# A change to a kernel

A Trainium2 kernel in Tile. Each change is traced through the code before it is run; then its result is given, and at the end why.

## The inputs

From the reference program:

~~~python
D_MODEL = 2048
BATCH = 1
SEQ = 1024
DEPTH = 1
HEAD_DIM = 128
N_Q_HEADS = 8
N_KV_HEADS = 2
GQA_GROUP = N_Q_HEADS // N_KV_HEADS
ATTN_WIDTH = N_Q_HEADS * HEAD_DIM
KV_WIDTH = N_KV_HEADS * HEAD_DIM
WINDOW = 128
BLOCK = 128
SPAN = BLOCK + 2 * WINDOW
N_BUCKETS = 32
MAX_DISTANCE = 128
POOL_SIZES = (2, 4, 8, 16)
N_POOL_GROUPS = len(POOL_SIZES)
POOL_WIDTH = D_MODEL // 2
POOL_GROUP_WIDTH = POOL_WIDTH // N_POOL_GROUPS
SPLIT_WIDTHS = (ATTN_WIDTH, KV_WIDTH, KV_WIDTH, ATTN_WIDTH, POOL_WIDTH, POOL_WIDTH)
SPLIT_POINTS = tuple(int(s) for s in np.cumsum(SPLIT_WIDTHS)[:-1])
IN_WIDTH = int(sum(SPLIT_WIDTHS))
N_BRANCHES = 2
EPS = 1e-6
NEG_INF = -1e30
kernel_name = "hybrid_swa_pool_gated_encoder"
_drawn_inputs = setup_inputs
def setup_inputs(seed: int = 0) -> dict:
    key = jax.random.key(seed)
    ks = jax.random.split(key, 18)
    D = D_MODEL
    nrm = lambda k, shape, s: jax.random.normal(k, shape, jnp.float32) * s
    return {
        "x": nrm(ks[0], (BATCH, SEQ, D), 1.0),
        "c": nrm(ks[1], (BATCH, D), 1.0),
        "rel_bias_table": nrm(ks[2], (N_BUCKETS, N_Q_HEADS), 0.5),
        "w_ada": nrm(ks[3], (DEPTH, D, 3 * D), 0.1 * D ** -0.5),
        "b_ada": nrm(ks[4], (DEPTH, 3 * D), 0.02),
        "pre_norm_g": 1.0 + nrm(ks[5], (DEPTH, D), 0.05),
        "post_norm_g": 1.0 + nrm(ks[6], (DEPTH, D), 0.05),
        "w_in": nrm(ks[7], (DEPTH, D, IN_WIDTH), D ** -0.5),
        "attn_sink": nrm(ks[8], (DEPTH, N_Q_HEADS), 0.5),
        "w_pool_group": nrm(ks[9], (DEPTH, N_POOL_GROUPS, POOL_GROUP_WIDTH, POOL_GROUP_WIDTH),
                            POOL_GROUP_WIDTH ** -0.5),
        "pool_scale": 1.0 + nrm(ks[10], (DEPTH, POOL_WIDTH), 0.1),
        "w_branch_attn": nrm(ks[11], (DEPTH, ATTN_WIDTH, D), ATTN_WIDTH ** -0.5),
        "w_branch_pool": nrm(ks[12], (DEPTH, POOL_WIDTH, D), POOL_WIDTH ** -0.5),
        "w_merge": nrm(ks[13], (DEPTH, D, N_BRANCHES * D), D ** -0.5),
        "b_merge": nrm(ks[14], (DEPTH, N_BRANCHES * D), 0.02),
        "w_out": nrm(ks[15], (DEPTH, D, D), D ** -0.5),
    }
def setup_inputs(seed=0):
    import zlib
    import numpy as np
    out = dict(_drawn_inputs(seed))
    spreads = {}
    factors = {'rel_bias_table': 8.0,
     'b_ada': 2.788,
     'pre_norm_g': 8.0,
     'post_norm_g': 8.0,
     'attn_sink': 8.0,
     'pool_scale': 8.0,
     'w_branch_attn': 5.722,
     'b_merge': 37.48}
    for name, (base, spread) in spreads.items():
        noise = np.random.default_rng([zlib.crc32(name.encode()), seed]).standard_normal(out[name].shape)
        drawn = base * np.exp(spread * noise) if base else spread * noise
        out[name] = __import__('jax').numpy.asarray(drawn.astype(out[name].dtype))
    for name, factor in factors.items():
        out[name] = (out[name] * factor).astype(out[name].dtype)
    return out
~~~

## The kernel

This version passes the check below. Parts that the changes do not touch are left out, as marked.

~~~python
import math
from collections import deque
from functools import partial
from contextlib import ExitStack, contextmanager
import numpy as np
import concourse.bass as bass
import concourse.tile as tile
from concourse import mybir
from concourse.masks import make_identity
from concourse._compat import with_exitstack
F32 = mybir.dt.float32
F32R = mybir.dt.float32r
AF = mybir.ActivationFunctionType
ALU = mybir.AluOpType
AX = mybir.AxisListType
PSUM = bass.MemoryType.PSUM
DRAM = bass.MemoryType.DRAM
P = 128
S = 1024
D = 2048
KT = D // P
NH = 8
# ... lines 23 to 25 left out
LINE = 512
# ... lines 27 to 32 left out
SEEDED = ("z0", "z1")
MOVING = ("B11", "T3", "T2", "B21", "T4", "T1", "B22")
@with_exitstack
def encoder_layer(ctx: ExitStack, tc: tile.TileContext, x, c, table, w_ada, b_ada, pre_g,
# ... lines 37 to 43 left out
    def pool(name, bufs=1, **kw):
        return tc.tile_pool(name=name, bufs=bufs, reuse_waits="tile", **kw)
    const = ctx.enter_context(pool("const"))
    big = ctx.enter_context(pool("big", 56))
    wp = ctx.enter_context(pool("wpool"))
    dram = ctx.enter_context(tc.tile_pool(name="dram", bufs=1, space=DRAM))
    psum = ctx.enter_context(tc.tile_pool(name="psum", bufs=4, space=PSUM))
    cnt, pairs_ = [0], [0]
    def uid(s):
        cnt[0] += 1
        return f"{s}_{cnt[0]}"
# ... lines 55 to 57 left out
        return big.tile(list(shape), dt, tag="big", name=uid(name))
    def f32(ap):
        return ap.bitcast(F32)
    def keep(ins):
        return tc.keep_in_program_order(ins)
    def split(hi, lo, src, pin=False):
# ... lines 64 to 68 left out
    def add(o, a, b, eng=None):
# ... lines 70 to 73 left out
    store = nc.sync.dma_start
    ident = const.tile([P, P], F32, name="ident")
# ... lines 76 to 79 left out
    cols = const.tile([P, 104], F32, name="cols")
# ... lines 81 to 88 left out
    line_d = dram.tile([NH, LINE], F32, name="line_d")
# ... lines 90 to 110 left out
    def fill_op(op, js, h1, h2, t2, now=3):
        def b11(j):
            put(op, "B11", j, h1[j][0])
            sub(h1[j][0], t2[j], h1[j][0])
        def b21(j):
            put(op, "B21", j, h2[j][0])
            sub(h2[j][0], h2[j][0], t2[j])
        groups = [b11] + [lambda j, n=n, s=s: put(op, n, j, s(j)) for n, s in
                          (("T3", lambda j: h1[j][0]), ("T2", lambda j: t2[j]))] + [b21] + \
            [lambda j, n=n, s=s: put(op, n, j, s(j)) for n, s in
             (("T4", lambda j: h2[j][0]), ("T1", lambda j: h1[j][1]), ("B22", lambda j: h2[j][1]))]
        def fill():
            for j in js:
                groups[0](j)
            groups.pop(0)
        for _ in range(now):
            fill()
        fills.extend([fill] * len(groups))
    def load_raws(w, n0, rows, js, pin=False):
# ... lines 130 to 139 left out
    def rows_apart(w, js, kh):
        r0 = (kh * len(js) + js[0]) * P
        return w[r0:r0 + len(js) * P].rearrange("(k p) n -> p k n", p=P)
    def rows_in_turn(part):
        def rows(w, js, kh):
            r0 = (part * 8 + 2 * js[0]) * P
            return w[r0:r0 + 2 * len(js) * P].rearrange("(k h p) n -> h p k n", h=2, p=P)[kh]
        return rows
    def load_parts(ev, part):
        parts = {}
        for blk in ("22", "21", "11", "12"):
            parts[blk] = ev.tile([P, 512], F32, tag="ev", name=uid("part"))
            load(parts[blk], part(blk))
        return parts
    def strassen(w, n0, rows, js, op, ev, finish, part=None, raws=None, given=(), bias=None, factor=None, ahead=False):
        nj = len(js)
        raws = raws or load_raws(w, n0, rows, js)
        a11, a21, a12, a22 = (raws[kh][:, :, nt * P:(nt + 1) * P] for kh in range(2) for nt in range(2))
        parts = load_parts(ev, part) if callable(part) else part
# ... lines 159 to 169 left out
        def new(name):
            return ev.tile([P, 512], F32, tag="ev", name=uid(name))
        def read(name, blk, ps):
            t = new(name)
            if bias and name == "u2":
                nc.scalar.activation(t, ps, AF.Identity, bias=bias[blk])
                add(t, t, parts[blk])
                return t
            if part is None or name == "u2":
                nc.scalar.activation(t, ps, AF.Copy)
# ... lines 180 to 182 left out
            elif part is not None:
                add(t, ps, parts[blk])
            return t
        def add_all(t, ps, blk):
            nc.vector.scalar_tensor_tensor(t, ps, bias[blk], parts[blk], op0=ALU.add, op1=ALU.add)
# ... lines 188 to 195 left out
        def first_weights():
# ... lines 197 to 203 left out
            add(a21, a21, a22)
            sub(a11, a21, a11)
            yield prep(a11)
        def times(blk):
            if bias:
                nc.vector.tensor_tensor(parts[blk], parts[blk], factor[:, int(blk[1]) - 1], ALU.mult)
        wts = first_weights()
        pairs_[0] += 1
        bx, bz, bv = bank("mm", "X"), bank(SEEDED[pairs_[0] % 2], "Z"), bank("mm", "V")
# ... lines 213 to 215 left out
        nc.scalar.activation(bz, bx, AF.Copy)
# ... lines 217 to 235 left out
        nc.scalar.activation(u4, bz, AF.Copy)
        add(p7, p7, u4)
# ... lines 238 to 243 left out
    def block(d, n0):
        def at(blk):
            r0 = n0 + (P if blk[0] == "2" else 0)
            s0 = 512 if blk[1] == "2" else 0
            return d[r0:r0 + P, s0:s0 + 512]
        return at
    def to_dram(dst, gate=False):
        def finish(blk, ps, addend, res):
            if ps is not None and addend is None:
                nc.scalar.activation(res, ps, AF.Copy)
            elif ps is not None:
                add(res, ps, addend)
            if gate:
                nc.scalar.activation(res, res, AF.Silu)
            store(dst(blk), res)
        return finish
    late, fills = [], deque()
    def flush():
        if late:
            next(late.pop())
# ... lines 264 to 276 left out
        late.append(gen)
    def weight_of(n0):
        return (w_in, n0) if n0 < NIN else (w_merge, n0 - NIN)
    mid = ExitStack()
    xa = mid.enter_context(pool("xa", 5))
    xa2 = mid.enter_context(pool("xa2"))
    ramp = ExitStack()
    rp = ramp.enter_context(pool("ramp"))
    ev_ctx = ExitStack()
# ... lines 286 to 298 stand in the diff
    ones = xa2.tile([P, P], F32, name="ones")
    nc.gpsimd.memset(ones, 1.0)
    b1 = xa2.tile([P, 4], F32, name="b1")
    shz = xa2.tile([P, 4, 32], F32, name="shz")
# ... lines 303 to 325 stand in the diff
        for q in qs:
            xts[si, q] = slot("xt", F32)
            keep(load(xts[si, q], x[si * P:(si + 1) * P, q * 512:(q + 1) * 512]))
    def fetch_halves(h):
        for si in range(4):
            if h == 0:
                xts[si, 0] = slot("xt", F32)
            keep(load(xts[si, 0][:, h * 256:(h + 1) * 256], x[si * P:(si + 1) * P, h * 256:(h + 1) * 256]))
    def claim_turned(ks):
        for k in ks:
            for s in range(2):
                if k % 4 == 3:
                    xT[k, s] = rp.tile([P, 512], F32, name=f"xT{k}_{s}")
# ... lines 339 to 342 left out
    def square_of(si, q, by_vector, to=None):
        xt = xts[si, q]
        to = xt if to is None else to
        if by_vector:
            keep(nc.vector.scalar_tensor_tensor(to, xt, 1.0, xt, op0=ALU.mult, op1=ALU.mult,
                                                accum_out=ssq_x[:, si, q:q + 1]))
        else:
            keep(nc.scalar.activation(to, xt, AF.Square, accum_out=ssq_x[:, si, q:q + 1]))
# ... lines 351 to 357 left out
    held = {(i, nt): xa.tile([P, 2, 512], F32, tag="xa", name=uid("held")) for i in range(2) for nt in "12"}
    def factors():
        t = ep.tile([P, 2, NB], F32, name="rms")
        keep(nc.vector.tensor_reduce(t[:, 0], ssq_x, op=ALU.add, axis=AX.X))
        keep(nc.scalar.activation(t[:, 1], t[:, 0], AF.Sqrt, bias=eps_t, scale=1.0 / D))
        keep(nc.vector.reciprocal(rstd, t[:, 1]))
    diags = []
    def factor_diagonals():
        for s in range(2):
            diags.append(ev.tile([P, 512], F32, tag="ev", name=uid("diag")))
            for m in range(4):
                at, factor = diags[s][:, m * P:(m + 1) * P], rstd[:, 4 * s + m:4 * s + m + 1]
                if m % 2:
                    keep(nc.scalar.activation(at, ident, AF.Copy, scale=factor))
                else:
                    keep(nc.vector.tensor_scalar(at, ident, factor, None, op0=ALU.mult))
    def spread_factors():
        for s, tag in enumerate(SEEDED):
            ps = bank(tag, "RB")
            keep(nc.tensor.matmul(ps, ones, diags[s], start=True, stop=True))
            keep(nc.scalar.activation(rb[:, s], ps, AF.Copy))
    def scale_row(si):
        keep(nc.scalar.activation(xts[si, 1], xts[si, 1], AF.Copy, scale=rstd[:, si:si + 1]))
    def turn_part(s, ks, tags):
        for k, tag in zip(ks, tags):
            tbanks[s, k] = bank(tag, "XT")
        for m in range(4):
            for k in ks:
                keep(nc.tensor.transpose(tbanks[s, k][:, m * P:(m + 1) * P],
                                         xts[4 * s + m, k // 4][:, k % 4 * P:(k % 4 + 1) * P], ident))
    def take_turned(s, k, by_vector):
        if by_vector:
            keep(nc.vector.tensor_copy(xT[k, s], tbanks[s, k]))
        else:
            keep(nc.scalar.activation(xT[k, s], tbanks[s, k], AF.Copy))
    def ada_tile(j, q):
        at = xa.tile([P, 2, 4, P], F32, tag="xa", name=uid("ada"))
        for kk in range(2):
            r0 = (2 * q + kk) * P
            keep(load(at[:, kk].rearrange("p (g h) n -> p g (h n)", g=2),
                      w_ada[r0:r0 + P, 0:2 * D].rearrange("p (g n) -> p g n", g=2)[:, :, j * 256:(j + 1) * 256]))
        return at
# ... lines 400 to 410 stand in the diff
            if q == 0:
                st_["pv"] = bank("at", "GEMV")
            pv = st_["pv"][:, 0:n * P]
            for kc in range(4 * q, 4 * q + 4):
                g = kc % 4 * 32
                keep(nc.tensor.matmul(pv[g:g + 32, :], vec[:, kc, :], tile_of(kc), start=kc < 4,
                                      stop=kc >= kcs - 4, tile_position=(0, g)))
            if 4 * q + 4 == kcs:
                st_["acc"] = xa2.tile([P, 4, P], F32, tag="acc", name=uid("acc"), bufs=2)
                keep(nc.scalar.activation(st_["acc"][:, 0:n], pv.rearrange("p (g n) -> p g n", g=n), AF.Copy))
        return [partial(step, q) for q in range(kcs // 4)] + [lambda: then(sum_columns(st_["acc"], n))]
    def scale_columns(j, pm):
        for kh in range(2):
            k = 2 * j + kh
            keep(nc.vector.tensor_scalar(modc[:, 1, kh, j:j + 1], pm[:, kh:kh + 1], b1[:, k:k + 1],
                                         cols[:, 48 + k:49 + k], op0=ALU.add, op1=ALU.mult))
    def shift_columns(pm):
        keep(nc.vector.tensor_tensor(modc[:, 0, :, 0:2], pm.rearrange("p (j h) -> p h j", h=2),
                                     cols[:, 16:20].rearrange("p (j h) -> p h j", h=2), ALU.add))
        keep(nc.vector.tensor_copy(shz[:, :, 0].rearrange("p (j h) -> p h j", h=2), modc[:, 0, :, 0:2]))
    def fetch_scales(j):
        tiles = []
        for m in range(KT // 2):
            tiles.append(slot("ada", F32, (P, 2, 256)))
            keep(load(tiles[m], w_ada[2 * m * P:(2 * m + 2) * P, D + j * 256:D + (j + 1) * 256]
# ... lines 436 to 443 left out
    def mod_columns(j, pm):
        tc.keep_in_program_order(nc.vector.tensor_tensor(
            modc[:, :, :, j], pm.rearrange("p (g h) -> p g h", g=2),
            cols[:, 16:48].rearrange("p (g k) -> p g k", g=2)[:, :, 2 * j:2 * j + 2], ALU.add))
        keep(nc.vector.scalar_tensor_tensor(modc[:, 1, :, j], modc[:, 1, :, j], 1.0,
                                            cols[:, 48 + 2 * j:50 + 2 * j], op0=ALU.add, op1=ALU.mult))
    def ada_slots(j, kcs=range(KT)):
        tiles = []
        for kc in kcs:
            tiles.append(slot("ada", F32, (P, 4, P)))
            load(tiles[-1].rearrange("p (g h) n -> p g (h n)", g=2),
                 w_ada[kc * P:(kc + 1) * P, 0:2 * D].rearrange("p (g n) -> p g n", g=2)
                 [:, :, j * 256:(j + 1) * 256])
        return tiles
    def modulation(j, tile_of, pin=False, apart=False):
        st_ = {}
        def step(q, between=None):
# ... lines 461 to 463 left out
            for kc in range(4 * q, 4 * q + 4):
                g = kc % 4 * 32
                ins = nc.tensor.matmul(pv[g:g + 32, :], scz[:, kc, :], tile_of(kc), start=kc < 4,
                                       stop=kc >= 12, tile_position=(0, g))
                if pin:
                    tc.keep_in_program_order(ins)
            if q == 3:
                acc = xa2.tile([P, 4, P], F32, tag="acc", name=uid("acc"), bufs=2)
                tc.keep_in_program_order(
                    nc.scalar.activation(acc, pv.rearrange("p (g n) -> p g n", g=4), AF.Copy))
                if between:
                    between()
                st_["acc"] = acc
                if not apart:
                    columns()
        def columns():
            mod_columns(j, sum_columns(st_["acc"]))
        return [partial(step, q) for q in range(4)] + [columns]
    def weigh(acc, t, kc):
        if kc == 0:
            ins = nc.vector.tensor_scalar(acc, t, sc[:, 0:1], None, op0=ALU.mult)
        else:
            ins = nc.vector.scalar_tensor_tensor(acc, t, sc[:, kc:kc + 1], acc,
                                                 op0=ALU.mult, op1=ALU.add)
        tc.keep_in_program_order(ins)
    def ada_sums(j):
        st_ = {}
        def load_(q):
            st_[q] = xa.tile([P, 2, 4, P], F32, tag="xa", name=uid("ada"))
            for kk in range(2):
                r0 = (2 * q + kk) * P
                keep(load(st_[q][:, kk].rearrange("p (g h) n -> p g (h n)", g=2),
                          w_ada[r0:r0 + P, 0:2 * D].rearrange("p (g n) -> p g n", g=2)
                          [:, :, j * 256:(j + 1) * 256]))
        def sum_(q):
            if q == 0:
                if j == 6:
                    accs["both"] = gp.tile([P, 1024], F32, tag="acc", name=uid("acc"), bufs=2)
                accs[j] = (xa2.tile([P, 512], F32, tag="acc", name=uid("acc"), bufs=2) if j < 6 else
                           accs["both"][:, (j - 6) * 512:(j - 5) * 512])
            at = st_.pop(q)
# ... lines 505 to 507 left out
    def modulate(eng, t, k, to=None):
        j, kh = k // 2, k % 2
        if eng is nc.scalar:
            return eng.activation(t if to is None else to, t, AF.Identity, scale=modc[:, 1, kh, j:j + 1], bias=modc[:, 0, kh, j:j + 1])
        return eng.tensor_scalar(t, t, modc[:, 1, kh, j:j + 1], modc[:, 0, kh, j:j + 1],
                                 op0=ALU.mult, op1=ALU.add)
    op = new_op()
    PAIRS = (NIN + 2 * D) // 256
# ... lines 516 to 537 left out
        for name, src in (("T3", b11), ("T4", b21), ("T1", b12), ("B22", b22)):
            put(op, name, j, src)
    right = {}
    def raw_operands(j, s, turned=False):
        for kh, name in enumerate(("B11", "B21") if s == 0 else ("B12", "B22")):
# ... lines 543 to 545 left out
            keep(nc.scalar.activation(hi, src, AF.Copy, scale=a))
            keep(nc.vector.scalar_tensor_tensor(lo, src, a, f32(hi), op0=ALU.mult, op1=ALU.subtract))
    def block_of(j, kh, s):
        return xT[2 * j + kh, s]
    def scale_turned(kh, s):
        for j in range(2):
            keep(nc.vector.scalar_tensor_tensor(block_of(j, kh, s), block_of(j, kh, s), modc[:, 1, kh, j:j + 1],
                                                rb[:, s], op0=ALU.mult, op1=ALU.mult))
# ... lines 554 to 556 left out
    def sums_unshifted():
# ... lines 558 to 561 left out
        for j in range(2):
            keep(nc.scalar.activation(op["T1"][j][0], block_of(j, 0, 1), AF.Copy))
# ... lines 564 to 570 left out
    def sums_over():
        for j in range(2):
            keep(sub(block_of(j, 0, 1), block_of(j, 1, 0), t2[j]))
            keep(nc.scalar.activation(op["T4"][j][0], block_of(j, 0, 1), AF.Copy))
# ... lines 575 to 578 left out
    def put_shifted(name, src_of, shift_of):
        for j in range(2):
            keep(nc.scalar.activation(op[name][j][0], src_of(j), AF.Identity, bias=shift_of(j)))
        for j in range(2):
            hi, lo = op[name][j]
            keep(nc.vector.scalar_tensor_tensor(lo, src_of(j), shift_of(j), f32(hi), op0=ALU.add, op1=ALU.subtract))
# ... lines 585 to 590 left out
    A = range(AHEAD_PAIRS)
    bias_of = {}
    def ramp_gen(js, i, parts, last, **kw):
        w, n0 = weight_of(RAMP_ORDER[i])
        dst = block(part_d, RAMP_ORDER[i]) if last else block(ramp_d[i], 0)
        return strassen(w, n0, rows_in_turn(0), js, op, ev, to_dram(dst), parts, raws.pop(0), ahead=True, **kw)
# ... lines 597 to 605 left out
    pc = bank(SEEDED[1], "pc")
    keep(nc.tensor.transpose(pc[:, 0:16], crow, ident[0:16, 0:16]))
# ... lines 608 to 637 left out
    def wide_weights(i, j, by_vector=False):
        hi, lo = (wp.tile([P, 2, 256], F32R, tag=t, name=uid(t), bufs=4) for t in ("whi", "wlo"))
        src = wide[i // 2, j][:, :, i % 2 * 256:i % 2 * 256 + 256]
        weights0[i, j] = hi, lo
        if by_vector:
            keep(nc.vector.tensor_copy(hi, src))
        else:
            keep(nc.scalar.activation(hi, src, AF.Copy))
        return partial(low_weights, lo, src, hi)
# ... lines 647 to 649 left out
    def plain_block(i, blk, j, tag=None, part=range(6)):
        nt, s = int(blk[0]) - 1, int(blk[1]) - 1
        whi, wlo = weights0[i, j]
        mov = (op["B11"][j], op["B21"][j]) if s == 0 else (right[j], op["B22"][j])
        if tag:
            opened[i, blk] = bank(tag, "PB")
        for n in part:
            kh, w, m = ((0, whi, 0), (1, whi, 0), (0, wlo, 0), (1, wlo, 0), (0, whi, 1), (1, whi, 1))[n]
            keep(nc.tensor.matmul(opened[i, blk], w[:, kh, nt * P:(nt + 1) * P], mov[kh][m], start=j == n == 0,
                                  stop=j == 1 and n == 5, skip_group_check=True))
    def hold(i, blk):
        keep(nc.scalar.activation(held[i, blk[0]][:, int(blk[1]) - 1], opened.pop((i, blk)), AF.Copy))
    def store_held():
        for (i, nt), t in held.items():
            r0 = (int(nt) - 1) * P
            keep(store(ramp_d[i][r0:r0 + P, :], t.rearrange("p a n -> p (a n)")))
    def put_by(i, blk):
        t = ev.tile([P, 512], F32, tag="ev", name=uid("c"))
        keep(nc.scalar.activation(t, opened.pop((i, blk)), AF.Copy))
        nc.gpsimd.dma_start(block(ramp_d[i], 0)(blk), t)
    def warm(n):
        b = bank("at", "WARM")
        for _ in range(n):
            keep(nc.tensor.matmul(b[:, 0:P], ident, ident, start=True, stop=True))
# ... lines 674 to 686 left out
    def turn_next(tags, by_vector=False):
        s, ks = rounds.popleft()
        turn_part(s, ks, tags)
        return [partial(take_turned, s, k, by_vector) for k in ks]
    def whole_block(i, blk):
        plain_block(i, blk, 0, "sc" if blk[1] == "1" else "mm")
        plain_block(i, blk, 1)
    g = row_sums(scz, scales[0], partial(scale_columns, 0), 2)
    g[0]()
    g[1]()
# ... lines 697 to 713 stand in the diff
    raw_operands(0, 1, True)
    for k in range(2):
        take_turned(1, k, k == 1)
    PAIR = (("12", "mm"), ("22", "mm"))
    for blk, tag in PAIR:
        plain_block(0, blk, 0, tag, range(2))
    for blk, _ in PAIR:
        plain_block(0, blk, 0, None, range(2, 6))
    turn_part(1, (2, 3), ("at", "at"))
    turn_part(0, (2, 3), SEEDED)
    for n in (1, 0):
        for k in (2, 3):
            take_turned(n, k, k == 3)
    wide_weights(1, 0)()
    for si in range(2):
        square_of(si, 0, si % 2 == 1)
# ... lines 730 to 735 stand in the diff
    raw_operands(1, 1)
# ... lines 737 to 743 stand in the diff
    plain_block(0, "11", 1)
    hold(0, "11")
    plain_block(0, "21", 1)
    hold(0, "21")
    norm_row(1)
    plain_block(0, "12", 1)
    hold(0, "12")
    wide_weights(2, 0)()
    norm_row(2)
    plain_block(0, "22", 1)
    hold(0, "22")
    plain_block(1, "11", 1)
    hold(1, "11")
    norm_row(3)
    plain_block(1, "21", 1)
    hold(1, "21")
    wide_weights(2, 1)()
# ... lines 761 to 779 left out
    low = [wide_weights(3, j) for j in range(2)]
# ... lines 781 to 783 left out
    for step in low:
# ... lines 785 to 809 left out
    keep(add(*(raws[0][kh][:, :, nt * P:(nt + 1) * P] for kh, nt in ((0, 1), (0, 1), (1, 1)))))
    keep(sub(*(raws[0][0][:, :, nt * P:(nt + 1) * P] for nt in (0, 1, 0))))
    dif = xa2.tile([P, 2], F32, name="dif")
# ... lines 813 to 831 left out
    late_sums = {5: group2[:1], 7: group2[1:4], 8: group2[4:], 17: group3[:4], 19: group3[4:],
                 11: (fetch_lines,), 24: (bias_rows,),
                 26: (lambda: keep(nc.vector.tensor_scalar(nsink_t, sink_t, -1.0, None, op0=ALU.mult)),)}
    side = deque((lambda n=n: [step() for step in late_sums.get(n, ())]) for n in range(27))
    parts = {}
    def get_parts(i, ev):
        parts[i] = load_parts(ev, block(ramp_d[i], 0))
# ... lines 839 to 842 left out
    def fetch_again(half):
# ... lines 844 to 849 left out
        def then(pm):
            t = xa2.tile([P, 4], F32, name=uid("bias"))
            keep(nc.vector.tensor_copy(t, pm))
# ... lines 853 to 856 left out
    for n, i in enumerate(range(AHEAD_PAIRS, RAMP)):
# ... lines 858 to 861 left out
        if i == RAMP - 1:
            at.append((4, partial(get_parts, SECOND[0], ev)))
# ... lines 864 to 893 left out
    ev = ev_ctx.enter_context(pool("ev1a", 6, side="right"))
# ... lines 895 to 942 left out
                gacc[q] = gp.tile([P, 1024], F32, tag="acc", name=uid("gacc"), bufs=2)
# ... lines 944 to 955 left out
        for k, src in enumerate((b_ada[0, 2 * D:3 * D], post_g[0])):
# ... lines 957 to 960 left out
        for n, src in enumerate(srcs):
# ... lines 962 to 969 left out
    def late_rows():
        pm = sum_rows("PMR", [accs[j] for j in range(4, 8)])
        gsum["m"] = xa.tile([P, 1024], F32, tag="xa", name="msum")[:, 0:512]
        nc.scalar.activation(gsum["m"], pm, AF.Copy)
    def late_columns():
        pt = bank("at", "PMT")
# ... lines 976 to 1017 left out
    ev = ev_ctx.enter_context(pool("ev1b", 6, side="right"))
# ... lines 1019 to 1028 left out
    def turn_x(si, q, xt):
        pt = bank("sc")
# ... lines 1031 to 1035 left out
    held = {}
# ... lines 1037 to 1056 left out
    ev = ev_ctx.enter_context(pool("ev2", 7, side="right"))
# ... lines 1058 to 1070 left out
    with pool("attn") as ap:
# ... lines 1072 to 1092 left out
        qraw, q, bt, g, pr, pv, opened = {}, {}, {}, {}, {}, {}, []
        LAG_T, LAG_V = 1, 2
        UNITS = [(hp, j) for hp in range(NH // 2) for j in range(NB)]
# ... lines 1096 to 1119 left out
        def scores(u, e):
# ... lines 1121 to 1132 left out
            nc.vector.tensor_tensor_reduce(out=p, in0=sps, in1=bt[e][:, off:off + n * P],
                                           scale=-1.0, scalar=nsink_t[:, h:h + 1], op0=ALU.add,
# ... lines 1135 to 1141 left out
        def turn(u, e):
            _, n = blk(UNITS[u][1])
# ... lines 1144 to 1146 left out
            pt = bank(("at", "sc")[e], "PT")
# ... lines 1148 to 1164 left out
        def gated(u, po):
            hp, j = UNITS[u]
            qs = slice(j % 4 * P, (j % 4 + 1) * P)
            for e in range(2):
                nc.vector.tensor_tensor(g[e][:, qs], po[:, e * P:(e + 1) * P], g[e][:, qs], ALU.mult)
                if j % 4 == 3:
                    h = 2 * hp + e
                    store(ya_d[h * P:(h + 1) * P, (j - 3) * P:(j + 1) * P], g[e])
        def step(u, e):
# ... lines 1174 to 1187 left out
            if e == 1:
                if opened:
                    gated(*opened.pop())
# ... lines 1191 to 1205 left out
    with pool("pool") as pp:
        pooled, sil = {}, {}
        def window(g, w, j):
# ... lines 1209 to 1215 left out
            while n < w:
                nxt = pp.tile([P, S + 2 * PAD], F32, tag="win", name=f"win{i}_{n}", bufs=2)
                d0, d1 = (1, 0) if n == 1 else (n // 2, n // 2)
                lo_, hi_ = lo_ + d0, hi_ - d1
                add(nxt[:, lo_:hi_], cur[:, lo_ - d0:hi_ - d0], cur[:, lo_ + d1:hi_ + d1])
                cur, n = nxt, 2 * n
            win = cur[:, PAD:PAD + S]
            for e in list(range(w // 2)) + list(range(S - w // 2 + 1, S)):
                n_e = min(S, e + w // 2) - max(0, e - w // 2)
                nc.vector.tensor_scalar(win[:, e:e + 1], win[:, e:e + 1], float(w) / n_e, None,
                                        op0=ALU.mult)
            nc.vector.scalar_tensor_tensor(win, win, 1.0 / w, u[:, PAD:PAD + S],
                                           op0=ALU.mult, op1=ALU.subtract)
# ... lines 1229 to 1233 left out
        def mix(g, j):
# ... lines 1235 to 1243 left out
            if i < NH - 1:
# ... lines 1245 to 1248 left out
            for s in range(2):
# ... lines 1250 to 1256 left out
                nc.vector.scalar_tensor_tensor(sg[:, sl], ps, cols[:, 96 + i:97 + i], sg[:, sl],
                                               op0=ALU.mult, op1=ALU.mult)
            store(yp_d[i * P:(i + 1) * P, :], sg)
# ... lines 1260 to 1273 left out
    def y_steps(yd, store_to, load=load):
        def get(k, s):
            t = sp.tile([P, 512], F32, tag="y", name=uid("y"), bufs=16)
            load(t, yd[k * P:(k + 1) * P, s * 512:(s + 1) * 512])
            h1, h2, _ = store_to
# ... lines 1279 to 1284 left out
    ys = [({}, {}, {}), ({}, {}, {})]
    side.extend(y_steps(ya_d, ys[0], nc.gpsimd.dma_start))
# ... lines 1287 to 1293 left out
    ev = ev_ctx.enter_context(pool("ev3", 6, side="right"))
    ssq = const.tile([P, NB, 4], F32, name="ssq_o")
    def put_op(n, jp, op, m, t2):
        name = MOVING[n]
        b11, b12, b21, b22 = (m[kh][jp][:, :, c * 256:(c + 1) * 256] for kh in range(2) for c in range(2))
        src = {"B11": b11, "T3": b11, "T2": t2[jp], "B21": b21, "T4": b21, "T1": b12, "B22": b22}[name]
        hi, lo = slot("mh", F32R, (P, 2, 256)), slot("ml", F32R, (P, 2, 256))
        split(hi, lo, src, True)
        op[name][jp] = hi, lo
        if name == "B11":
            keep(sub(b11, t2[jp], b11))
        elif name == "B21":
            keep(sub(b21, b21, t2[jp]))
# ... lines 1307 to 1313 stand in the diff
            ysrc.close()
            ev_ctx.close()
            ev_ctx = ExitStack()
            ev = ctx.enter_context(pool("ev4", 4, side="right"))
            mr = ctx.enter_context(pool("mraw", side="right"))
            def merged_tiles():
                return [[mr.tile([P, 2, 512], F32, tag="m", name=uid("m"), bufs=2 * JP) for _ in range(JP)]
                        for _ in range(2)]
            def merged_sums(m, t2, jp):
# ... lines 1323 to 1331 left out
        def fetch_gate(i, blk, b=b):
            gt = ev.tile([P, 512], F32, tag="gt", name=uid("gt"), bufs=4)
            load(gt, block(proj_d, NIN + b * D + i * 256)(blk))
            gates[i, blk] = gt
            shut.append((gt, 64 + b * KT + 2 * i + (1 if blk[0] == "2" else 0)))
        def open_gate():
            gt, col = shut.popleft()
            keep(nc.scalar.activation(gt, gt, AF.Sigmoid, bias=cols[:, col:col + 1]))
        sums_to = {}
        def fetch_sum(i, blk, b=b):
            if blk[1] == "1":
                dst = mt[int(blk[0]) - 1][i // 2][:, i % 2]
            else:
                dst = ev.tile([P, 512], F32, tag="pv", name=uid("pv"), bufs=2)
# ... lines 1346 to 1351 left out
        for _ in range(4):
            fetch_gate(*wanted.popleft())
        for i in range(8):
            def finish(blk, ps, addend, res, gates=gates, shut=shut, open_gate=open_gate, i=i, b=b):
                gt = gates.pop((i, blk))
                if ps is not None and addend is None:
                    keep(nc.vector.tensor_tensor(res, ps, gt, ALU.mult))
                else:
                    if ps is not None:
                        add(res, ps, addend)
                    keep(nc.vector.tensor_tensor(res, res, gt, ALU.mult))
                if b == 0:
                    store(block(mp_d, i * 256)(blk), res)
                else:
                    dst = sums_to.pop((i, blk))
                    add(dst, dst, res)
                    if blk[1] == "2":
                        store(block(m_d, i * 256)(blk), dst)
# ... lines 1370 to 1379 left out
            run(strassen(w, i * 256, rows_apart, range(4), op, ev, finish), side,
# ... lines 1381 to 1387 left out
    def weights(name, i, jp):
# ... lines 1389 to 1391 left out
        else:
            n0 = (name[1] == "2") * (D // 2) + i * 512
            load(raw, wo_rows(int(name[2]) - 1)[:, 2 * jp:2 * jp + 2, n0:n0 + 512])
        return raw
    def out_mm(pb, op, name, j, t, w, first, last):
        ts_ = slice(t * P, (t + 1) * P)
        hi, lo = (o_[:, j % 2, ts_] for o_ in op[name][j // 2])
        nc.tensor.matmul(pb, hi, w[0], start=first, stop=False, skip_group_check=True)
        nc.tensor.matmul(pb, lo, w[0], start=False, stop=False, skip_group_check=True)
        nc.tensor.matmul(pb, hi, w[1], start=False, stop=last, skip_group_check=True)
    xrow, held = {}, {}
    def rows_of(T, n):
        return out[T * P:(T + 1) * P, n * 512:(n + 1) * 512]
    def square(src, T, n):
        nc.scalar.activation(bank("at", "junk"), src, AF.Square, accum_out=ssq[:, T, n:n + 1])
    def row_scale(T):
        s_ = const.tile([P, 3], F32, tag="st", name=uid("st"), bufs=4)
        nc.vector.tensor_reduce(s_[:, 0:1], ssq[:, T], op=ALU.add, axis=AX.X)
        nc.scalar.activation(s_[:, 1:2], s_[:, 0:1], AF.Sqrt, bias=eps_t, scale=1.0 / D)
        nc.vector.reciprocal(s_[:, 2:3], s_[:, 1:2])
        return s_[:, 2:3]
    def rest_of_row(T):
        s_ = const.tile([P, 3], F32, tag="st", name=uid("st"), bufs=4)
        nc.vector.tensor_reduce(s_[:, 1:2], ssq[:, T, 2:4], op=ALU.add, axis=AX.X)
        add(s_[:, 1:2], s_[:, 1:2], ssq[:, T, 0:1])
        nc.vector.tensor_scalar(s_[:, 0:1], s_[:, 1:2], 1.0 / D, EPS, op0=ALU.mult, op1=ALU.add)
        return s_
    def scale_of(T, s_):
# ... lines 1420 to 1428 stand in the diff
        return load(xrow[T, n], x[T * P:(T + 1) * P, n * 512:(n + 1) * 512])
    def row_tiles():
        m = mr.tile([P, 2, 512], F32, tag="m", name=uid("mo"), bufs=2 * JP)
        return m[:, 0], m[:, 1]
    first_raws = []
    last_raws, last_weights = [], []
    def fetch_last_weight(j):
        last_raws.append(slot("wr", F32))
        keep(load(last_raws[j], ws_rows("S4")[:, j, 512:1024]))
    def split_last_weight(j):
        last_weights.append((slot("whi"), slot("wlo")))
        split(*last_weights[j], last_raws[j], True)
    def out_pair(half, i, op, between, after=None):
# ... lines 1442 to 1445 left out
        def fetch_gain():
            for nh in range(2):
                g[nh] = ev.tile([P, 512], F32, tag="ev", name=uid("pg"))
                n0 = nh * (D // 2) + i * 512
                load(g[nh], pg_d[0:1, n0:n0 + 512].to_broadcast([P, 512]))
        def split_weights(wname):
            for jp in range(JP):
                raw = first_raws.pop(0) if wname == "A11" and first_raws else weights(wname, i, jp)
# ... lines 1454 to 1475 left out
        def tiles(name):
            tag, bufs = {"p7": ("gt", 4), "u2": ("gt", 4), "c11": ("ev", 4), "u4": ("pv", 2)}[name]
            return [ev.tile([P, 512], F32, tag=tag, name=uid(name), bufs=bufs) for _ in range(2)]
        def copies(ts, pbs):
            for t in range(2):
                nc.scalar.activation(ts[t], pbs[t], AF.Copy)
            return ts
        def result(blk, t, src, dst):
            T, nh = half * 4 + (int(blk[1]) - 1) * 2 + t, int(blk[0]) - 1
            n = 2 * nh + i
            square(src, T, n)
            nc.vector.tensor_tensor(dst, src, g[nh], ALU.mult)
            if stays:
                held[T, n] = dst
            else:
                nc.gpsimd.dma_start(o_d[T * P:(T + 1) * P, n * 512:(n + 1) * 512], dst)
        def kept(tag):
            return list(row_tiles()) if half == 1 and i == 0 else tiles(tag)
        bx, bz, bv = ([bank(tag, b) for tag in tags] for b, tags in
                      (("X", ("mm", "mm")), ("Z", SEEDED), ("V", ("sc", "sc"))))
        product("A11", "B11", bx, True)
        fetch_gain()
        for t in range(2):
            nc.scalar.activation(bz[t], bx[t], AF.Copy)
# ... lines 1500 to 1508 left out
        for t in range(2):
            add(u2[t], bv[t], u2[t])
            result("21", t, u2[t], u2[t])
        product("S1", "T1", bz)
        u4 = copies([slot("u4", F32) for _ in range(2)] if final else tiles("u4"), bz)
        for t in range(2):
            add(p7[t], p7[t], u4[t])
# ... lines 1516 to 1518 left out
            c12 = kept("u4")
            for t in range(2):
                result("12", t, bz[t], c12[t])
            return
        after()
        c12 = [slot("c12", F32) for _ in range(2)]
        rest = [rest_of_row(6 + t) for t in range(2)]
        for t in range(2):
            for j, w in enumerate(last_weights):
# ... lines 1528 to 1534 stand in the diff
    side = deque()
    ring = deque()
    def first_rows(T, n):
        def place(name):
            ring.rotate(-1)
            return ring[-1]
        def fetch():
            if (T, n) not in held:
                held[T, n] = place("fo")
                keep(load(held[T, n], o_d[T * P:(T + 1) * P, n * 512:(n + 1) * 512]))
            keep(fetch_x_block(T, n, place))
        def put_out():
            if T not in scales:
                scales[T] = row_scale(T)
            finish_block(T, n, scales[T], nc.gpsimd.dma_start)
        return fetch, put_out
    def steps(n):
        for _ in range(n):
# ... lines 1553 to 1572 left out
    def between_10(n, jp):
        if n == 0:
            put_op(6, jp, ops[1], nextm, nextt2)
            if jp == JP - 1:
                for _ in range(4):
                    ring.extend(row_tiles())
                todo = [first_rows(T, b) for b, Ts in ((1, (2, 3, 0, 1)), (3, range(4)), (0, range(4)), (2, range(4)))
                        for T in Ts]
# ... lines 1581 to 1599 left out
    def third_block():
        assert not side
        for T in (4, 5):
            scale = row_scale(T)
            for b in range(4):
                finish_block(T, b, scale)
# ... lines 1606 to 1609 left out
_INS = ['x', 'c', 'rel_bias_table', 'w_ada', 'b_ada', 'pre_norm_g', 'post_norm_g', 'w_in',
        'attn_sink', 'w_pool_group', 'pool_scale', 'w_branch_attn', 'w_branch_pool', 'w_merge',
        'b_merge', 'w_out']
def _bucket_rows():
# ... lines 1614 to 1619 left out
    rows = np.zeros((33, LINE), np.float32)
    ok = n <= 128
    rows[bucket[ok], np.arange(LINE)[ok]] = 1.0
    rows[32, ~ok] = NEG
    return rows
def kernel(**inputs):
# ... lines 1626 to 1630 left out
    for name, a in given:
        arrays[f"in_{name}_dram"] = a
        args.append(nc.dram_tensor(f"in_{name}_dram", a.shape, mybir.dt.from_np(a.dtype),
                                   kind="ExternalInput").ap())
    args.append(nc.dram_tensor("out_0_dram", (1, S, D), F32, kind="ExternalOutput").ap())
# ... lines 1636 to 1639 left out
~~~

## The check

Each version is built for the chip and then run in the instruction-level simulator with its race detector on. The run must end, and the outputs must be finite and agree with the reference within bounds. A version can fail by a data race, a semaphore race, a deadlock, NaN or inf, wrong values, a read of memory that it has not written, or a refusal by the build. The simulator fills memory that was never written with NaN and refuses most reads of bytes that still belong to an earlier tile. Tile gives a tile its slot at its first write; tiles of one tag take their slots in the order in which the code first writes them, while other ready work may be reordered; a deadlock over slots is found when the kernel is built.

## Change 1, to the kernel above

~~~diff
--- before.py
+++ after.py
@@ -286,13 +286,16 @@
     ev = ev_ctx.enter_context(pool("ev1", 9, side="right"))
     early = ExitStack()
     ep = early.enter_context(pool("early", side="right"))
-    rows = ev.tile([P, 512], F32, tag="ev", name="rows")[0:104, 0:P]
+    rows = ev.tile([P, 512], F32, tag="ev", name="rows")[0:48, 0:P]
     crow = ev.tile([P, 512], F32, tag="ev", name="crow")[0:16, 0:P]
     keep(nc.scalar.dma_start(crow, c[0].rearrange("(r p) -> r p", p=P)))
-    for r0, src in ((0, c[0]), (16, b_ada[0, 0:D]), (32, b_ada[0, D:2 * D]),
-                    (48, pre_g[0]), (64, b_merge[0]), (96, pool_scale[0])):
-        n = src.shape[0] // P
-        keep(nc.gpsimd.dma_start(rows[r0:r0 + n, :], src.rearrange("(r p) -> r p", p=P)))
+    def fetch_rows(to, *srcs):
+        r0 = 0
+        for src in srcs:
+            n = src.shape[0] // P
+            keep(nc.gpsimd.dma_start(to[r0:r0 + n, :], src.rearrange("(r p) -> r p", p=P)))
+            r0 += n
+    fetch_rows(rows, b_ada[0, 0:2 * D], pre_g[0])
     nsink_t = const.tile([P, NH], F32, name="nsink_t")
     scz = xa2.tile([P, KT, 32], F32, name="scz")
     nc.vector.memset(scz, 0.0)
@@ -303,23 +306,30 @@
     nc.gpsimd.memset(shz, 0.0)
     def small_vectors():
         pr = bank("at", "pr")
-        keep(nc.tensor.transpose(pr[:, 0:104], rows, ident[0:104, 0:104]))
-        keep(nc.vector.tensor_copy(cols, pr[:, 0:104]))
+        keep(nc.tensor.transpose(pr[:, 0:48], rows, ident[0:48, 0:48]))
+        keep(nc.vector.tensor_copy(cols[:, 16:64], pr[:, 0:48]))
         keep(nc.vector.tensor_scalar(b1, cols[:, 32:36], 1.0, None, op0=ALU.add))
-    tab = const.tile([33, NH], F32, name="tab")
+    tab = xa2.tile([33, 32], F32, name="tab")
     nc.gpsimd.memset(tab, 1.0)
     lines = {}
     def fetch_lines():
-        lines["oh"] = ev.tile([P, 512], F32, tag="ev", name="oh")[0:33, :]
-        keep(nc.gpsimd.dma_start(tab[0:32, :], table))
+        t = ev.tile([P, 512], F32, tag="ev", name="oh")
+        lines["oh"], lines["rows"] = t[0:33, :], t[64:104, 0:P]
+        keep(nc.gpsimd.dma_start(tab[0:32, 0:NH], table))
         keep(nc.gpsimd.dma_start(lines["oh"], onehot))
         keep(nc.gpsimd.dma_start(sink_t, sink[0:1, :].to_broadcast([P, NH])))
+        fetch_rows(lines["rows"], b_merge[0], pool_scale[0])
     def bias_rows():
         pb = bank("at", "BIAS")
-        keep(nc.tensor.matmul(pb[0:NH, :], tab, lines["oh"], start=True, stop=True))
-        bl = ev.tile([P, 512], F32, tag="ev", name="bl")[0:NH, :]
-        keep(nc.scalar.activation(bl, pb[0:NH, :], AF.Copy))
-        nc.gpsimd.dma_start(line_d, bl)
+        for g in range(4):
+            keep(nc.tensor.matmul(pb[32 * g:32 * g + 32, 0:P], tab, lines["oh"][:, g * P:(g + 1) * P],
+                                  start=True, stop=True, tile_position=(0, 32 * g)))
+        keep(nc.tensor.transpose(pb[:, P:P + 40], lines["rows"], ident[64:104, 64:104]))
+        bl = ev.tile([P, 512], F32, tag="ev", name="bl")[:, 0:P]
+        keep(nc.scalar.activation(bl, pb[:, 0:P], AF.Copy))
+        keep(nc.vector.tensor_copy(cols[:, 64:104], pb[:, P:P + 40]))
+        for g in range(4):
+            nc.gpsimd.dma_start(line_d[:, g * P:(g + 1) * P], bl[32 * g:32 * g + NH])
     PART = [range(8), range(8, 16)]
     xT, xts, tbanks = {}, {}, {}
     def fetch_row(si, qs):
@@ -400,11 +410,8 @@
     def sum_columns(acc, n=4):
         pt = bank("at", "PM")
         for g in range(n):
-            keep(nc.tensor.transpose(pt[:, g * P:(g + 1) * P], acc[:, g, :], ident))
-        pm = xa2.tile([P, 4], F32, tag="pm", name=uid("pm"), bufs=2)
-        keep(nc.vector.tensor_reduce(pm[:, 0:n], pt.rearrange("p (g k r) -> p g k r", g=4, k=4)[:, 0:n, :, 0],
-                                     op=ALU.add, axis=AX.X))
-        return pm
+            keep(nc.tensor.matmul(pt[:, g:g + 1], acc[:, g, :], ones[:, 0:1], start=True, stop=True))
+        return pt[:, 0:n]
     def row_sums(vec, tile_of, then, n=4, kcs=KT):
         st_ = {}
         def step(q):
@@ -697,17 +704,20 @@
     g[2]()
     small_vectors()
     g[3]()
+    turn_part(0, (0,), SEEDED[:1])
+    low = wide_weights(0, 0, True)
     g[4]()
-    wide_weights(0, 0, True)()
-    turn_part(0, (0, 1), SEEDED)
+    turn_part(0, (1,), SEEDED[1:])
+    low()
     raw_operands(0, 0, True)
     for k in range(2):
         take_turned(0, k, k == 1)
     PAIR = (("11", "sc"), ("21", "sc"))
     for blk, tag in PAIR:
-        plain_block(0, blk, 0, tag, range(2))
-    for blk, _ in PAIR:
-        plain_block(0, blk, 0, None, range(2, 4))
+        plain_block(0, blk, 0, tag, (0,))
+    for n in (2, 1, 3):
+        for blk, _ in PAIR:
+            plain_block(0, blk, 0, None, (n,))
     turn_part(1, (0, 1), ("at", "at"))
     for blk, _ in PAIR:
         plain_block(0, blk, 0, None, range(4, 6))
@@ -730,6 +740,7 @@
     g = row_sums(scz, scales[1], partial(scale_columns, 1), 2)
     for step in g[:4]:
         step()
+    plain_block(1, "11", 0, SEEDED[0], range(2))
     g[4]()
     wide_weights(0, 1)()
     raw_operands(1, 0)
@@ -737,7 +748,7 @@
     for si in range(2, 8):
         square_of(si, 0, si % 2 == 1)
     keep(nc.scalar.activation(ep.tile([P, 1], F32, name="root"), eps_t, AF.Sqrt))
-    plain_block(1, "11", 0, SEEDED[0])
+    plain_block(1, "11", 0, None, range(2, 6))
     plain_block(1, "21", 0, SEEDED[1])
     wide_weights(1, 1)()
     norm_row(0)
@@ -1307,7 +1318,7 @@
     ops = [new_op(JP), new_op(JP)]
     for b, w in enumerate((w_ba, w_bp)):
         op = new_op()
-        fill_op(op, range(4), *ys[b], now=7 if b else 3)
+        fill_op(op, range(4), *ys[b], now=3)
         if b == 0:
             side.extend(y_steps(yp_d, ys[1]))
         else:
@@ -1420,9 +1431,9 @@
         nc.scalar.activation(s_[:, 1:2], ssq[:, T, 1:2], AF.Sqrt, bias=s_[:, 0:1], scale=1.0 / D)
         nc.vector.reciprocal(s_[:, 2:3], s_[:, 1:2])
         return s_[:, 2:3]
-    def finish_block(T, n, scale, store=store):
+    def finish_block(T, n, scale, store=store, eng=nc.vector):
         r = held.pop((T, n))
-        keep(nc.vector.scalar_tensor_tensor(r, r, scale, xrow.pop((T, n)), op0=ALU.mult, op1=ALU.add))
+        keep(eng.scalar_tensor_tensor(r, r, scale, xrow.pop((T, n)), op0=ALU.mult, op1=ALU.add))
         store(rows_of(T, n), r)
     def fetch_x_block(T, n, tile_of):
         xrow[T, n] = tile_of("xr")
@@ -1528,7 +1539,9 @@
                 out_mm(bz[t], op, "B22", j, t, w, False, j == len(last_weights) - 1)
             result("12", t, bz[t], c12[t])
             scale = scale_of(6 + t, rest[t])
-            for n in (0, 2, 3, 1):
+            if t == 1:
+                finish_block(6 + t, 3, scale, nc.scalar.dma_start, nc.gpsimd)
+            for n in (0, 2, 1) if t == 1 else (0, 2, 3, 1):
                 finish_block(6 + t, n, scale)
     nextm, nextt2 = [], {}
     scales = {}
~~~

### Trace

1. Hunks in order.
- `rows` shrinks to 48 partitions. `fetch_rows` fills it from `b_ada` and `pre_g`.
- `small_vectors` writes `cols[:, 16:64]`. `tab` becomes [33, 32] in `xa2`.
- `fetch_lines` places `rows` at partitions 64:104 of the `oh` tile. `bias_rows` makes four matmuls and a transpose into one `at` bank.
- `sum_columns` becomes matmuls with `ones`, and a PSUM slice is returned.
- The ramp's turns, low weights and `plain_block` parts are reordered.
- `fill_op(..., now=3)` applies to both branches.
- `finish_block` takes `eng`, and block (7, 3) goes to GpSimd with a scalar-queue store.

2. Row counts. `b_ada[0, 0:2*D]` has 4096/128 = 32 rows, at 0..31. `pre_g` has 16 rows, at 32..47. The transpose gives 48 columns, copied to `cols[:, 16:64]`: b_ada at 16..47, pre_g at 48..63, as `cols[:, 32:36]` and `cols[:, 48 + k:49 + k]` expect. The printed readers start at column 16; `c` has its own route through `crow` and `pc`. Whether an omitted line reads `cols[:, 0:16]` is not visible.

3. Late rows. `b_merge` gives 32 rows and `pool_scale` 8, together 40, so `t[64:104]` is exactly filled. The copy lands at `cols[:, 64:104]`: merge biases at 64..95, pool scale at 96..103. The readers `cols[:, 64 + b * KT + ...]` and `cols[:, 96 + i:97 + i]` match. They are written by side step 24, while the printed readers are in the pool and gate phases.

4. `bias_rows` values. For g = 0, K = 33 and M = 32, output partitions 0..31, columns 0..127. For g = 3, partitions 96..127 get one-hot columns 384..511. `tab` is memset to 1.0 everywhere, then rows 0..31, columns 0..7 come from the table, so all 32 columns are defined. `bl[32 * g:32 * g + NH]` takes the eight heads into `line_d[:, g * P:(g + 1) * P]`. All of `pb[:, 0:P]` is written before the copy. `ident[64:104, 64:104]` starts at the same partition as the rows and is an identity block.

5. Does that bank carry a PE conflict? The matmuls contract partitions 0..32, so they lie in the lower row strips. The transpose contracts 64..103, in the upper strips, and writes all quadrants of the same `pb`. The Trainium skill's PSUM page says different row tiles must not write one bank at the same time, and that software must keep them apart. Tile puts nothing but queue order between the g = 3 matmul and the transpose. This is a possible collision. The ScalarE and VectorE reads of `pb` share a bank but belong to one tile, and Tile orders that pair. The question stays open as a risk.

6. `sum_columns`. Old: row 0 of each 32-row group, four values summed. New: all 128 partitions of `acc[:, g, :]` summed against `ones[:, 0:1]`. Rows 1..31 of each group come from columns 1..31 of `scz` or `shz`. Both are memset to zero, with `shz[:, :, 0]` the only printed fill of `shz`. Those rows are therefore zero and the sum agrees. Output column g receives the 128 sums, the earlier layout.

7. Consumers of the returned PSUM slice. `scale_columns` has one PSUM tensor and two SBUF scalars. `shift_columns` and `mod_columns` pair it with SBUF `cols`. The bias callback copies it. Each has one PSUM tensor input on VectorE, which is legal. Each start clears bits only, and nothing accumulates across columns, so column 0 survives the start of column 1.

8. Ramp order. `turn_part(0, (0,), SEEDED[:1])` and then k = 1 in z1 write the same `tbanks` keys. `low()` runs before the first part that uses `wlo`. Part 0 goes first on both sc banks and alone has `j == n == 0`; then 2, 1, 3 and 4, 5 follow. All six terms are present and stop is on j = 1, n = 5.

9. Early `plain_block(1, "11", 0, SEEDED[0], range(2))`. Its weights come from `wide_weights(1, 0)()` above. The previous printed z0 occupant, turn (0, 2), is read by `take_turned`. The later call has tag None and range(2, 6), so the opened bank continues. No printed line between takes z0; lines 730 to 735 show no other z0 use.

10. `fill_op` for b = 1. The function builds seven groups in the order B11, T3, T2, B21, T4, T1, B22. With now=7 every group was traced at once and `fills` received nothing. With now=3 only B11, T3 and T2 are traced. Four closures go to `fills`, and will read `h2[j][0]`, `t2[j]`, `h1[j][1]` and `h2[j][1]`, B21 also writing `h2[j][0]` in place.

11. What lies between the call and those closures? In the same iteration, the `else` branch executes `ysrc.close()` and `ev_ctx.close()`, then opens `ev4` and `mraw` on the right side. The sources `ys[1]` are filled by `y_steps` from `sp` tiles with tag "y", bufs=16. Sixteen tiles of 2 KiB are 32 KiB per partition. `mraw` holds 2 * JP tiles of 4 KiB; if JP is 4, that is the same 32 KiB. The line that enters `sp` into `ysrc` is left out, but the name and the former now=7 for exactly this branch fit it.

12. First trips after the close. Group B21 for j = 0 would split `h2[0][0]`, a tile of a closed pool, and then write over it. Meanwhile `fetch_sum` puts `mp_d` blocks into `mt[...]`, new tiles of `mraw`. With b = 0 no close stands there, so now=3 is harmless on that branch. With b = 1 the four late groups use storage already handed back, and new `mraw` or `ev4` tiles may own it. If Tile instead held the release for the late readers, it would be a slot wait; the printed lines do not decide that.

13. Final hunk. For t = 1, T = 7 and n = 3, `held`, `xrow` and the scale are printed as SBUF tiles, where the `dst` lines are visible. GpSimd is barred only from PSUM. The remaining loop (0, 2, 1) pops each other key once. Each row block is stored once.

14. Weighing. The strongest fault is the closed pool: four of seven operand groups are read after `ysrc.close()`, on every schedule. The shared bank across row tiles in `bias_rows` is earlier in the run but only a possible fault. A slot deadlock is the alternative shape of the first fault. The forecast is a read of storage that no longer belongs to the y tiles.

Verdict before the run: it reads memory that it has not written, or goes out of bounds (chance of passing: 24 in 100).

### Result

The version was refused by the build.

~~~text
ValueError: I-20282: Engine Pool is invalid for TensorScalarPtr instruction. Must be DVE. A scalar_tensor_tensor runs only on the Vector engine (DVE), and the compiler refuses the program. Use nc.vector.scalar_tensor_tensor
  line 1650, in kernel: encoder_layer(tc, *args)
  line 1622, in encoder_layer: out_pair(1, 1, ops[1], between_11, third_block)
  line 1543, in out_pair: finish_block(6 + t, 3, scale, nc.scalar.dma_start, nc.gpsimd)
  line 1436, in finish_block: keep(eng.scalar_tensor_tensor(r, r, scale, xrow.pop((T, n)), op0=ALU.mult, op1=ALU.add))
~~~

## Trying a fix

The message names an engine and an operation: Pool may not run TensorScalarPtr, the form that `scalar_tensor_tensor` takes. Its last three frames are the call `out_pair(1, 1, ops[1], between_11, third_block)`, the call `finish_block(6 + t, 3, scale, nc.scalar.dma_start, nc.gpsimd)` at t = 1, and `keep(eng.scalar_tensor_tensor(...))`. The change's new parameter `eng` set it off: before, that line was fixed to `nc.vector`. Step 13 tested only whether the operands lie in SBUF, not whether the engine has the instruction. A repair has to give block (7, 3) the product with `scale` and the sum with `xrow` in operations its engines run. ScalarE can scale, as `scale_row` does, and GpSimd can add two SBUF tensors. Patching `finish_block` keeps the block off VectorE; no other printed call passes `nc.gpsimd` as `eng`.

~~~diff
--- before.py
+++ after.py
@@ -1434,5 +1434,9 @@
     def finish_block(T, n, scale, store=store, eng=nc.vector):
         r = held.pop((T, n))
-        keep(eng.scalar_tensor_tensor(r, r, scale, xrow.pop((T, n)), op0=ALU.mult, op1=ALU.add))
+        if eng is nc.vector:
+            keep(eng.scalar_tensor_tensor(r, r, scale, xrow.pop((T, n)), op0=ALU.mult, op1=ALU.add))
+        else:
+            keep(nc.scalar.activation(r, r, AF.Copy, scale=scale))
+            keep(eng.tensor_tensor(r, r, xrow.pop((T, n)), ALU.add))
         store(rows_of(T, n), r)
     def fetch_x_block(T, n, tile_of):
~~~

The refused instruction is gone: ScalarE multiplies `r` by the per-partition scale, GpSimd adds `xrow`, and Tile orders both before the scalar-queue store. No tile is added, and any extra rounding is negligible. The refusal came while the kernel was still being traced, so later checks were hidden. The main one is `now=3` after `ysrc.close()`: overlapping tiles wait for earlier tiles' last uses, which permits late reads but could make a deadlock. The row tiles in `bias_rows` are a smaller risk. Chance of passing: 66 in 100.

The patched version passed the check.

The run confirms the cause and that the two-instruction form builds and agrees with the reference; the patched version was not run on a chip. It cures the fault: block (7, 3) is added on GpSimd and stored from the scalar queue, as the change intended. It gives up the single fused instruction, adding one on ScalarE. That this form rounds once more, as the try says, is not shown by anything printed; the agreement rests on the run. The passing run covers the change's other hunks only together, so none is proven alone.

## Why change 1 failed

The rule is that an engine must accept the operation itself, beyond reaching the operands' memory. For this instruction it comes from the builder's message alone. A `tensor_tensor` add, by contrast, is an operation that the Trainium skill's GPSIMD page describes on that engine. Before the change, the fixed `nc.vector` in `finish_block` protected every caller.

On a chip. The build refuses this version, so no program exists and nothing reaches a chip.

The trace in hindsight. Step 13 went wrong. It closed the new engine with "GpSimd is barred only from PSUM", without asking whether Pool accepts the operation. Every other printed `scalar_tensor_tensor` is on `nc.vector`, a hint though not a proof.

Steps 10 to 12 built the forecast on `now=3` and `ysrc.close()`. The patched version keeps both and passed, so no read of handed-back storage was reported there. Step 12 left the release undecided, yet step 14 called the fault present "on every schedule"; that certainty had no support. The line that enters `sp` into `ysrc` is left out, so the pass does not show whether such a wait took place here.

Step 5's suspicion, matmuls from rows 0..32 and a transpose from rows 64..103 into one `at` bank, also stands in the patched version. The simulator reported nothing. The Trainium skill's PSUM page asks software to keep different row tiles apart in one bank, and Tile gives two TensorE accesses to a bank no more than queue order; whether they overlap on hardware was not run.

To carry over. When a change passes an engine as a parameter or moves an instruction to another engine, check that this engine accepts that exact operation, separately from whether it can reach the operands' memory. By the message, a `scalar_tensor_tensor` runs only on the Vector engine, whatever its two operations.
